# A change to a kernel

A Trainium2 kernel in raw Bass. Each change is traced through the code before it is run; then its result is given, and at the end why.

## The inputs

From the reference program:

~~~python
D_MODEL = 1024
BATCH = 1
SEQ = 512
DEPTH = 2
DEC_BATCH = 8
DEC_SEQ = 16
PAST_LEN = 256
CHUNK = 64
N_HEADS = 8
HEAD_DIM = 64
ATT_W = N_HEADS * HEAD_DIM
IDX_HEADS = 4
IDX_DIM = 64
TOPK_MAX = 256
CONV_W = 512
CONV_K = 3
D_FF = 2816
Q_BLOCK = 64
ROPE_THETA = 10000.0
EPS = 1e-6
NEG = -1e30
IDX_SCALE = (IDX_DIM ** -0.5) * (IDX_HEADS ** -0.5)
IN_SIZES = (ATT_W, ATT_W, ATT_W, IDX_HEADS * IDX_DIM, IDX_DIM, IDX_HEADS, CONV_W, CONV_W, CONV_W, 2 * D_MODEL)
W_IN_COLS = sum(IN_SIZES)
kernel_name = 'dsa_shortconv_macaron_stream_step'
_drawn_inputs = setup_inputs
def setup_inputs(seed: int = 0) -> dict:
    key = jax.random.key(seed)
    ks = jax.random.split(key, 20)
    f = jnp.float32
    def w(k, shape, fan_in):
        return jax.random.normal(k, shape, f) * (fan_in ** -0.5)
    def gain(k, shape):
        return 1.0 + 0.01 * jax.random.normal(k, shape, f)
    return {
        'x_prompt': jax.random.normal(ks[0], (BATCH, SEQ, D_MODEL), f),
        'x_sample': jax.random.normal(ks[1], (DEC_BATCH, DEC_SEQ, D_MODEL), f),
        'cache_k': jax.random.normal(ks[2], (DEPTH, DEC_BATCH, PAST_LEN, N_HEADS, HEAD_DIM), f),
        'cache_v': jax.random.normal(ks[3], (DEPTH, DEC_BATCH, PAST_LEN, N_HEADS, HEAD_DIM), f),
        'cache_kidx': jax.random.normal(ks[4], (DEPTH, DEC_BATCH, PAST_LEN, IDX_DIM), f),
        'state_conv': jax.random.normal(ks[5], (DEPTH, DEC_BATCH, CONV_K - 1, CONV_W), f),
        'ffn1_norm': gain(ks[6], (DEPTH, D_MODEL)),
        'ffn1_up': w(ks[7], (DEPTH, D_MODEL, 2 * D_FF), D_MODEL),
        'ffn1_down': w(ks[8], (DEPTH, D_FF, D_MODEL), D_FF),
        'mix_norm': gain(ks[9], (DEPTH, D_MODEL)),
        'w_in': w(ks[10], (DEPTH, D_MODEL, W_IN_COLS), D_MODEL),
        'conv_w': w(ks[11], (DEPTH, CONV_K, CONV_W), CONV_K),
        'w_branch': w(ks[12], (DEPTH, ATT_W + CONV_W, D_MODEL), ATT_W),
        'w_out': w(ks[13], (DEPTH, D_MODEL, D_MODEL), D_MODEL),
        'ffn2_norm': gain(ks[14], (DEPTH, D_MODEL)),
        'ffn2_up': w(ks[15], (DEPTH, D_MODEL, 2 * D_FF), D_MODEL),
        'ffn2_down': w(ks[16], (DEPTH, D_FF, D_MODEL), D_FF),
        'final_norm': gain(ks[17], (D_MODEL,)),
    }
def setup_inputs(seed=0):
    import zlib
    import numpy as np
    out = dict(_drawn_inputs(seed))
    spreads = {}
    factors = {'ffn1_norm': 4.025,
     'ffn2_norm': 51.784,
     'final_norm': 188.797,
     'mix_norm': 3.648,
     'cache_k': 3.185,
     'cache_v': 4.357}
    for name, (base, spread) in spreads.items():
        noise = np.random.default_rng([zlib.crc32(name.encode()), seed]).standard_normal(out[name].shape)
        drawn = base * np.exp(spread * noise) if base else spread * noise
        out[name] = __import__('jax').numpy.asarray(drawn.astype(out[name].dtype))
    for name, factor in factors.items():
        out[name] = (out[name] * factor).astype(out[name].dtype)
    return out
~~~

## The kernel

This version passes the check below. Parts that the changes do not touch are left out, as marked.

~~~python
from contextlib import ExitStack
import numpy as np
import concourse.bass as bass
from concourse import mybir
D_MODEL, SEQ, DEPTH, STREAMS, NEW, PAST = 1024, 512, 2, 8, 16, 256
HEADS, HD, ATT_W = 8, 64, 512
IDX_HEADS, CONV_W, D_FF = 4, 512, 2816
EPS = 1e-6
TOP_PROMPT = min(256, SEQ // 4)
TOP_STREAM = min(256, (PAST + NEW) // 4)
P = 128
T = SEQ + STREAMS * NEW
HALF = T // 2
KB = D_MODEL // P
TT = T // P
FB = D_FF // P
GROUPS = [8, 7, 7]
# ... lines 18 to 30 stand in the diff
NEG = -1e30
TAKEN = -3.0e38
MASK = -float(2 ** 100)
IDX_UNITS = [(t, h) for t in (3, 2, 1) for h in range(IDX_HEADS)] + [(4, h) for h in range(IDX_HEADS)]
IDX_COLS = {1: 2 * P, 2: 3 * P, 3: 4 * P, 4: PAST + P}
# ... lines 36 to 39 left out
for _b in range(STREAMS):
    ATT_UNITS.append(("stream", _b, 0))
    ATT_UNITS += [("prompt", (4 * _b + i) // HEADS, (4 * _b + i) % HEADS) for i in range(4)]
NU = len(ATT_UNITS)
GROUP_OF, _g = [], -1
for _kind, _, _h in ATT_UNITS:
    _g += 1 if _kind == "stream" or _h % 2 == 0 else 0
# ... lines 47 to 54 stand in the diff
    PIECES[_i * (NU + 1) // (LATE_CONV * KB)].append(divmod(_i, KB))
F = mybir.dt.float32
R = mybir.dt.float32r
B16 = mybir.dt.bfloat16
ALU = mybir.AluOpType
ACT = mybir.ActivationFunctionType
AX = mybir.AxisListType.X
def build(nc, wts, x_in, gains_in, cos_in, sin_in, ident_in, bmask_in, convw_in, state_in,
          kcache_in, vcache_in, kidx_in, y_out, k_out, v_out, ki_out, conv_out):
    ctx = ExitStack()
    with ctx:
        spot = [(nc.sbuf_base + 31) // 32 * 32]
        def at(name, shape, dt, offset):
            return nc.alloc_sbuf_tensor_at(name, shape, dt, offset=offset)
# ... lines 69 to 73 left out
        x, _ = new("x", [P, KB, T])
        h_hi, _ = new("h_hi", [P, KB, T], R)
        h_lo, _ = new("h_lo", [P, KB, T], R)
        g_hi, _ = new("g_hi", [P, KB, T], R)
        g_lo, _ = new("g_lo", [P, KB, T], R)
        w_raw, _ = new("w_raw", [P, 2, KB * P])
        w_hi, _ = new("w_hi", [P, 2, KB * P], R)
        w_lo, _ = new("w_lo", [P, 2, KB * P], R)
        m_hi, mix_at = new("m_hi", [P, KB, T], R)
        m_lo, _ = new("m_lo", [P, KB, T], R)
        part = 4 * T
        qT = at("qT", [P, AB, T], F, mix_at)
        kT = at("kT", [P, AB, T], F, mix_at + 4 * part)
        qiT = at("qiT", [P, 2, T], F, mix_at + 8 * part)
        kiT = at("kiT", [P, T], F, mix_at + 10 * part)
        v_sb = at("v_sb", [P, TT, ATT_W], F, mix_at + 11 * part)
        masks = at("masks", [P, 10 * P], B16, mix_at + 15 * part)
        cos_t, _ = new("cos_t", [P, T])
        sin_t, _ = new("sin_t", [P, T])
        r, _ = new("r", [P, T])
        sq, sq_at = new("sq", [P, T])
# ... lines 95 to 100 stand in the diff
        qi_diag = at("qi_diag", [P, 2, 4, P], F, cache_at + 12 * KB * P)
        assert 4 * 9 * P + 4 * SLOTS <= 8 * KB * P
        tmp, _ = new("tmp", [P, 3, T])
        prob, prob_at = new("prob", [P, 2, 4 * P])
        bmask_f = at("bmask_f", [P, P], F, prob_at)
        prob3 = at("prob3", [P, 4 * P], F, mix_at + 10 * part)
        pT = at("pT", [P, 2, 4 * P], F, mix_at + 8 * part)
        probs = [prob[:, 0, :], prob[:, 1, :], prob3[:, :]]
        s_mask, _ = new("s_mask", [P, IDX_COLS[4]], B16)
        bmask, _ = new("bmask", [P, P], B16)
        ident, _ = new("ident", [P, P])
        ident_b, _ = new("ident_b", [P, P], B16)
        spread, _ = new("spread", [P, 2, HEADS, NEW], B16)
        ones, _ = new("ones", [P, 1])
        gains, _ = new("gains", [P, (3 * DEPTH + 1) * KB])
        gain, _ = new("gain", [P, KB])
        convw, _ = new("convw", [P, CB, 3])
        state, _ = new("state", [P, CB, STREAMS, 2])
        tails, _ = new("tails", [P, CB, 2 + 2 * STREAMS])
        top8, _ = new("top8", [P, 4, 8])
        wi, _ = new("wi", [P, TT, IDX_HEADS])
        r_tok, _ = new("r_tok", [P, TT])
        neg_max, _ = new("neg_max", [P, 4])
        total, _ = new("total", [P, 4])
        inv, _ = new("inv", [P, 4])
        waited, _ = new("waited", [P, 1])
        lin = [ctx.enter_context(nc.psum_tensor(f"lin{i}", [P, 2, 512], F)) for i in range(2)]
# ... lines 128 to 133 stand in the diff
        def res(slot):
            return lin[slot][:, :, 0:HALF]
        def flat(slot):
            return lin[slot][:, :, :].rearrange("p a n -> p (a n)")
        class Signal:
            def __init__(self, name, per_layer, ahead=0):
                self.sem = ctx.enter_context(nc.semaphore(name))
                self.per_layer, self.ahead = per_layer, ahead
            def count(self, L, k):
                return L * self.per_layer + (k + self.ahead)
# ... lines 144 to 148 left out
        lo_ready = Signal("lo_ready", TILES)
        tile_done = Signal("tile_done", TILES)
        evacuated = Signal("evacuated", RESULTS, 2)
# ... lines 152 to 158 left out
        h_hi_done = Signal("h_hi_done", 3 * KB, KB)
        h_ready = Signal("h_ready", 3 * KB, KB)
        sum_done = Signal("sum_done", 3, 1)
        mean_done = Signal("mean_done", 3, 1)
# ... lines 163 to 173 stand in the diff
        idx_products = Signal("idx_products", 16)
        relu_done = Signal("relu_done", 16)
        idx_added = Signal("idx_added", 16)
        scores_ready = Signal("scores_ready", 1)
# ... lines 178 to 195 left out
        pv_done = Signal("pv_done", NU)
# ... lines 197 to 202 left out
        m_ready = Signal("m_ready", KB)
# ... lines 204 to 212 left out
        def _(sp):
            for s in range(2):
                sp.dma_start(w_raw[:, s, :], wts[s]).then_inc(raw_in[s], 16)
            with sp.Fori(0, ALL_TILES // 2) as i:
                for s in range(2):
                    sp.wait_ge(lo_ready.sem, 2 * i + (s + 1))
                    sp.dma_start(w_raw[:, s, :], wts[2 * i + (s + 2)]).then_inc(raw_in[s], 16)
        @block.gpsimd
        def _(pool):
            with pool.Fori(0, ALL_TILES // 2 + 1) as i:
                for s in range(2):
                    pool.wait_ge(hi_ready.sem, 2 * i + (s + 1))
                    nc.gpsimd.tensor_tensor(w_lo[:, s, :], w_raw[:, s, :], w_hi[:, s, :].bitcast(F),
                                            ALU.subtract).then_inc(lo_ready.sem, 1)
        @block.tensor
        def _(pe):
            def passes(out, s, c, rhs_hi, rhs_lo, first, last):
                whi, wlo = w_hi[:, s, c * P:(c + 1) * P], w_lo[:, s, c * P:(c + 1) * P]
                for n, (w, a) in enumerate(((whi, rhs_hi), (whi, rhs_lo), (wlo, rhs_hi))):
                    for half in range(2):
# ... lines 233 to 245 stand in the diff
                pe.wait_ge(evacuated.sem, evacuated.count(L, m - 1))
                pe.wait_ge(lo_ready.sem, lo_ready.count(L, n + 1))
                for c in range(KB):
                    if c == KB - 1:
                        sum_squares(L, p)
# ... lines 251 to 264 stand in the diff
                for half in range(2):
                    ins = nc.tensor.matmul(bank[:, 2 + half, 0:HALF], ones[:, 0:1].to_broadcast([P, P]),
                                           acc[:, half * HALF:(half + 1) * HALF], start=True, stop=True)
                ins.then_inc(sum_done.sem, 1)
# ... lines 269 to 288 left out
            def idx_unit(L, u):
                t, h = IDX_UNITS[u]
                out = bank[:, u % 4, :]
                lane = slice(64 * (h % 2), 64 * (h % 2) + 64)
                if u >= 4:
                    pe.wait_ge(relu_done.sem, relu_done.count(L, u - 3))
                if t < 4:
                    ins = nc.tensor.matmul(out[:, 0:IDX_COLS[t]], qiT[lane, h // 2, t * P:(t + 1) * P],
                                           kiT[lane, 0:IDX_COLS[t]], start=True, stop=True)
                else:
                    pe.wait_ge(qi_placed.sem, qi_placed.count(L, h + 1))
                    for pair in range(4):
                        nc.tensor.matmul(out[:, 0:PAST], qi_diag[:, h % 2, pair, :], ki_cache[:, pair, :],
                                         start=pair == 0, stop=pair == 3)
                    ins = nc.tensor.matmul(out[:, PAST:PAST + P], qiT[lane, h // 2, SEQ:T], kiT[lane, SEQ:T],
                                           start=True, stop=True)
                ins.then_inc(idx_products.sem, 1)
# ... lines 306 to 340 left out
            def weigh(L, u):
# ... lines 342 to 355 left out
                else:
                    lane = slice(64 * (h % 2), 64 * (h % 2) + 64)
                    for b in range(nb):
                        ins = nc.tensor.matmul(out[lane, 0:P], v_sb[:, b, h * HD:(h + 1) * HD],
                                               pT[:, u % 2, b * P:(b + 1) * P], start=b == 0, stop=b == nb - 1)
                ins.then_inc(pv_done.sem, 1)
            pe.wait_ge(ones_set, 1)
            with pe.Fori(0, DEPTH) as L:
# ... lines 364 to 401 stand in the diff
                pe.wait_ge(masks_ready.sem, masks_ready.count(L, 1))
                pe.wait_ge(evacuated.sem, evacuated.count(L, m))
                for step in range(NU + 3):
                    if step < NU:
                        logits(L, step)
                    for tile, c in PIECES[step]:
                        n, m = CONV_AT + EARLY_CONV + tile, CONV_RES + EARLY_CONV + tile
                        if c == 0:
                            pe.wait_ge(evacuated.sem, evacuated.count(L, m))
                            pe.wait_ge(lo_ready.sem, lo_ready.count(L, n + 1))
                        ins = passes(res(0), n % 2, c, h_hi[:, c, :], h_lo[:, c, :], c == 0, c == KB - 1)
                        if c == KB - 1:
                            ins.then_inc(tile_done.sem, 1)
# ... lines 415 to 418 left out
                with pe.Fori(0, KB // 2) as jj:
                    pe.wait_ge(o_kept.sem, o_kept.count(L, NG))
                    pe.wait_ge(evacuated.sem, evacuated.count(L, GATE_RES))
                    for j2 in range(2):
                        for s in range(2):
                            pe.wait_ge(evacuated.sem, evacuated.count(L, GATE_RES - 1 + 2 * j2 + s + 4 * jj))
                            ring = (3 * j2 + s) % 2
                            pe.wait_ge(lo_ready.sem, lo_ready.count(L, GATE_AT + 1 + 3 * j2 + s + 6 * jj))
                            for c in range(KB):
                                ins = passes(res(s), ring, c, h_hi[:, c, :], h_lo[:, c, :], c == 0, c == KB - 1)
                            ins.then_inc(tile_done.sem, 1)
                        ring = (3 * j2 + 2) % 2
                        pe.wait_ge(o_att_lo.sem, o_att_lo.count(L, AB))
                        pe.wait_ge(lo_ready.sem, lo_ready.count(L, GATE_AT + 3 + 3 * j2 + 6 * jj))
                        pe.wait_ge(mixed.sem, mixed.count(L, 3 * j2 + 6 * jj))
                        for part_ in range(2):
                            for c in range(AB):
                                b = part_ * AB + c
                                ins = passes(bank[:, 2 * part_:2 * part_ + 2, 0:HALF], ring, b,
# ... lines 438 to 446 stand in the diff
        def _(act):
            def split(L, k, i=0, step=2):
                s = k % 2
                act.wait_ge(tile_done.sem, L * TILES + (k - 1) + (step * i))
                act.wait_ge(raw_in[s], L * (8 * TILES) + 16 * (k // 2 + 1) + (8 * step) * i)
                nc.scalar.activation(w_hi[:, s, :], w_raw[:, s, :], ACT.Copy).then_inc(hi_ready.sem, 1)
# ... lines 453 to 457 left out
            def root(L, p):
                act.wait_ge(mean_done.sem, mean_done.count(L, p))
                nc.scalar.activation(tmp[:, 1, :], tmp[:, 0, :], ACT.Sqrt).then_inc(root_done.sem, 1)
            def closing(L, n0, m0, p):
                for j in range(KB):
                    split(L, n0 + j + 2)
                    def arrived():
                        if j:
                            act.wait_ge(acc_done.sem, acc_done.count(L, (p - 1) * KB + j))
                        act.wait_ge(evacuated.sem, evacuated.count(L, m0 + j + 1))
                    norm_block(j, arrived)
                root(L, p)
            def ffn(L, f, n0, m0):
                done = 0
                for g, nb in enumerate(GROUPS):
                    with act.Fori(0, nb) as i:
                        split(L, n0 + 2, i)
                        act.wait_ge(evacuated.sem, evacuated.count(L, m0 + 1 + 2 * i))
                        nc.scalar.activation(tmp[:, 1, :], tmp[:, 0, :], ACT.Silu).then_inc(silu_done.sem, 1)
                        split(L, n0 + 3, i)
                        act.wait_ge(evacuated.sem, evacuated.count(L, m0 + 2 + 2 * i))
                        nc.scalar.activation(g_hi[:, i, :], tmp[:, 2, :], ACT.Copy).then_inc(g_hi_done.sem, 1)
# ... lines 480 to 493 left out
            def place_qi(L, h):
                if h >= 2:
                    act.wait_ge(idx_products.sem, idx_products.count(L, 12 + h - 1))
                src = qiT[64 * (h % 2):64 * (h % 2) + 64, h // 2, SEQ:T].rearrange(
                    "p (pair par t) -> p pair par t", pair=4, par=2)
                for par in range(2):
                    dst = qi_diag[64 * par:64 * par + 64, h % 2, :, :].rearrange(
                        "p pair n -> p (pair n)")
                    dst = diagonal(dst, 16 * par, P + 2 * NEW, 4)
                    ins = nc.scalar.activation(dst, src[:, :, par, :], ACT.Copy)
                ins.then_inc(qi_placed.sem, 1)
            def load_cache(L, b):
                act.dma_start(caches[:, b % 2, 0, :], kcache_in[L, b]).then_inc(cache_in[b % 2].sem, 16)
                act.dma_start(caches[:, b % 2, 1, :], vcache_in[L, b]).then_inc(cache_in[b % 2].sem, 16)
            def place_q(L, b):
                if b >= 2:
                    act.wait_ge(logits_done.sem, logits_done.count(L, 5 * (b - 2) + 1))
                for par in range(2):
                    dst = q_diag[64 * par:64 * par + 64, b % 2, :, :].rearrange("p c n -> p (c n)")
                    dst = diagonal(dst, 16 * par, P + 2 * NEW, AB)
                    src = qT[64 * par:64 * par + 64, :, SEQ + NEW * b:SEQ + NEW * (b + 1)]
                    nc.scalar.activation(dst, src, ACT.Copy)
                nc.scalar.activation(spread[:, b % 2, :, :],
                                     ident_b[:, NEW * b:NEW * (b + 1)].unsqueeze(1).to_broadcast([P, HEADS, NEW]),
                                     ACT.Copy).then_inc(q_placed.sem, 1)
# ... lines 519 to 526 left out
            def take_turned(L, u):
                n = unit_columns(u)
                if u >= 2:
                    act.wait_ge(pv_done.sem, pv_done.count(L, u - 1))
                act.wait_ge(turned.sem, turned.count(L, u + 1))
                nc.scalar.activation(pT[:, u % 2, 0:n], turn_bank[:, 0:n], ACT.Copy).then_inc(pT_done.sem, 1)
# ... lines 533 to 535 left out
            for dst, src in ((ident[:, :], ident_in), (cos_t[:, :], cos_in), (sin_t[:, :], sin_in),
                             (bmask_f[:, :], bmask_in)):
                act.dma_start(dst, src).then_inc(consts_in, 16)
            for s in range(2):
                act.wait_ge(raw_in[s], 16)
                nc.scalar.activation(w_hi[:, s, :], w_raw[:, s, :], ACT.Copy).then_inc(hi_ready.sem, 1)
# ... lines 542 to 549 left out
            with act.Fori(0, DEPTH) as L:
                ffn(L, 0, FFN1_AT, 0)
                act.dma_start(convw[:, :, :], convw_in[L]).then_inc(layer_in.sem, 16)
                act.dma_start(state[:, :, :, :], state_in[L]).then_inc(layer_in.sem, 16)
                act.dma_start(ki_cache[:, :, :], kidx_in[L]).then_inc(layer_in.sem, 16)
                n = MIX_AT
                m = MIX_RES
                turns = 0
# ... lines 558 to 567 stand in the diff
                    ct, what = divmod(n - CONV_AT, 3)
                    if what == 1:
                        act.wait_ge(evacuated.sem, evacuated.count(L, m + 1))
                        nc.scalar.activation(tails[:, ct, 0:2], tmp[:, 1, SEQ - 2:SEQ], ACT.Copy)
                        nc.scalar.activation(
                            tails[:, ct, 2:].rearrange("p (b t) -> p b t", t=2),
                            tmp[:, 1, SEQ:T].rearrange("p (b t) -> p b t", t=NEW)[:, :, NEW - 2:NEW],
                            ACT.Copy).then_inc(tails_kept.sem, 1)
# ... lines 576 to 602 stand in the diff
                load_cache(L, 1)
                act.wait_ge(stored.sem, stored.count(L, 16))
                act.dma_start(k_out[L], kT[:, :, :]).then_inc(stored.sem, 16)
                act.dma_start(v_out[L], v_sb[:, :, :]).then_inc(stored.sem, 16)
                place_q(L, 0)
                for step in range(NU + 3):
                    if step < NU:
                        kind, b, _ = ATT_UNITS[step]
                        exps(L, step)
                        if kind == "stream" and b + 1 < STREAMS:
# ... lines 613 to 621 stand in the diff
                            conv_result(CONV_AT + EARLY_CONV + tile, CONV_RES + EARLY_CONV + tile)
                act.wait_ge(tails_kept.sem, tails_kept.count(L, CB))
                act.dma_start(conv_out[L], tails[:, :, :]).then_inc(tails_stored.sem, 16)
                act.wait_ge(o_kept.sem, o_kept.count(L, NG))
                for c in range(AB):
                    nc.scalar.activation(g_hi[:, c, :], qT[:, c, :], ACT.Copy).then_inc(o_att_hi.sem, 1)
                act.wait_ge(stored.sem, stored.count(L, 48))
                with act.Fori(0, KB // 2) as jj:
                    for j2 in range(2):
                        for s in range(2):
                            split(L, GATE_AT + 3 * j2 + s + 2, jj, 6)
                            act.wait_ge(evacuated.sem, evacuated.count(L, GATE_RES + 1 + 2 * j2 + s + 4 * jj))
                            nc.scalar.activation(tmp[:, s, :], tmp[:, s, :], ACT.Sigmoid).then_inc(gate_done.sem, 1)
                        split(L, GATE_AT + 3 * j2 + 4, jj, 6)
                        act.wait_ge(mixed.sem, mixed.count(L, 3 * j2 + 3 + 6 * jj))
                        nc.scalar.activation(m_hi[:, 2 * jj + j2, :], tmp[:, 2, :], ACT.Copy).then_inc(m_hi_done.sem, 1)
# ... lines 638 to 640 left out
            for j in range(KB):
                act.wait_ge(y_scaled, j + 1)
                act.dma_start(y_out[:, j * T:(j + 1) * T], x[:, j, :]).then_inc(y_stored, 16)
            act.wait_ge(y_stored, 16 * KB)
        @block.vector
        def _(dve):
            def leave(L, n, m, s, out, scaled_by, factor=None):
                dve.wait_ge(tile_done.sem, tile_done.count(L, n + 1))
# ... lines 649 to 653 left out
                ins.then_inc(evacuated.sem, 1)
# ... lines 655 to 689 left out
            def ffn(L, f, n0, m0):
                done = 0
                for g, nb in enumerate(GROUPS):
# ... lines 693 to 705 left out
                    if g < len(GROUPS) - 1:
                        with dve.Fori(0, KB // 2) as i:
                            for s in range(2):
                                dve.wait_ge(tile_done.sem, tile_done.count(L, n0 + s + 1 + 2 * i))
                                xb = x[:, 2 * i + s, :]
                                nc.vector.scalar_tensor_tensor(out=halves(xb), in0=res(s), scalar=0.5,
                                                               in1=halves(xb), op0=ALU.mult,
                                                               op1=ALU.add).then_inc(evacuated.sem, 1)
# ... lines 714 to 721 left out
            def add_head(L, u):
                t, h = IDX_UNITS[u]
                dve.wait_ge(relu_done.sem, relu_done.count(L, u + 1))
                part_ = prob[:, u % 2, 0:IDX_COLS[t]]
# ... lines 726 to 733 left out
            def choose_round(L, k):
                tiles = [t for t in (3, 2, 1, 4) if k < ROUNDS[t]]
                whole = {t: s_scores[:, :] if t == 4 else scores_of(t) for t in tiles}
                if k:
                    dve.wait_ge(top_taken.sem, top_taken.count(L, k))
                else:
                    dve.wait_ge(scores_ready.sem, scores_ready.count(L, 1))
                nc.vector.memset(waited[:, :], 0.0)
                for t in tiles:
                    ins = nc.vector.max(top8[:, t - 1, :], whole[t])
                ins.then_inc(top_found.sem, 1)
                dve.wait_ge(top_found.sem, top_found.count(L, k + 1))
                nc.vector.memset(waited[:, :], 0.0)
                for t in tiles:
                    ins = nc.vector.match_replace(whole[t], top8[:, t - 1, :], whole[t], TAKEN)
                ins.then_inc(top_taken.sem, 1)
            def masks_from_scores(L):
                dve.wait_ge(top_taken.sem, top_taken.count(L, NROUNDS))
                for t in (1, 2, 3):
                    at_ = t * (t + 1) * P // 2
                    nc.vector.tensor_scalar(masks[:, at_:at_ + IDX_COLS[t]], scores_of(t), -2e38, MASK,
                                            ALU.is_gt, ALU.mult)
                nc.vector.tensor_scalar(s_mask[:, :], scores_of(4), -2e38, MASK, ALU.is_gt,
                                        ALU.mult).then_inc(masks_ready.sem, 1)
                nc.vector.memset(q_diag[:, :, :, :], 0.0).then_inc(q_diag_cleared.sem, 1)
# ... lines 759 to 766 stand in the diff
            def convolve(L, ct):
                u, y = tmp[:, 1, :], tmp[:, 2, :]
                us = u[:, SEQ:T].rearrange("p (b t) -> p b t", t=NEW)
                ys = y[:, SEQ:T].rearrange("p (b t) -> p b t", t=NEW)
                w = [convw[:, ct, i:i + 1] for i in range(3)]
                st = state[:, ct, :, :]
                nc.vector.tensor_scalar(y, u, w[2], None, ALU.mult).then_inc(conv_step.sem, 1)
# ... lines 774 to 781 left out
                nc.vector.tensor_tensor(y, y, r[:, :], ALU.mult).then_inc(conv_step.sem, 1)
                dve.wait_ge(conv_step.sem, conv_step.count(L, 8 * ct + 8))
            def row_max(L, u):
                dve.wait_ge(logits_done.sem, logits_done.count(L, u + 1))
                nc.vector.tensor_reduce(out=neg_max[:, u % 3:u % 3 + 1], in_=logit_banks[u % 3][:, 0:unit_columns(u)],
                                        axis=AX, op=ALU.max, negate=True).then_inc(max_done.sem, 1)
            def normalise(L, u):
# ... lines 789 to 792 left out
                nc.vector.tensor_scalar(p_, p_, inv[:, u % 3:u % 3 + 1], None, ALU.mult).then_inc(prob_done.sem, 1)
            def keep_out(L, u):
                kind, a, h = ATT_UNITS[u]
                g = GROUP_OF[u]
                dve.wait_ge(pv_done.sem, pv_done.count(L, u + 1))
# ... lines 798 to 806 left out
            nc.vector.memset(ones[:, :], 1.0).then_inc(evacuated.sem, 1)
            nc.vector.memset(inv[:, :], 1.0).then_inc(evacuated.sem, 1)
            nc.vector.memset(neg_max[:, :], 0.0).then_inc(mixed.sem, 1)
            dve.wait_ge(evacuated.sem, 2)
# ... lines 811 to 819 left out
            nc.vector.tensor_copy(ident_b[:, :], ident[:, :]).then_inc(ident_in_place, 1)
            reciprocal_root(0, 0)
            with dve.Fori(0, DEPTH) as L:
# ... lines 823 to 825 left out
                nc.vector.memset(s_scores[:, PAST + P:SLOTS], -TAKEN).then_inc(diag_cleared.sem, 1)
                dve.wait_ge(diag_cleared.sem, diag_cleared.count(L, 1))
                nc.vector.memset(masks[0:64, 64:P], MASK)
                n, m = MIX_AT, MIX_RES
# ... lines 830 to 881 stand in the diff
                        if ct:
                            dve.wait_ge(o_conv_lo.sem, o_conv_lo.count(L, ct))
                        leave(L, n, m, s, tmp[:, 0, :], r[:, :])
                        dve.wait_ge(evacuated.sem, evacuated.count(L, m + 1))
                        nc.vector.tensor_tensor(tmp[:, 0, :], tmp[:, 0, :], r[:, :], ALU.mult).then_inc(cx_scaled.sem, 1)
                    elif what == 1:
                        if ct:
                            dve.wait_ge(tails_kept.sem, tails_kept.count(L, ct))
                        dve.wait_ge(tile_done.sem, tile_done.count(L, n + 1))
                        dve.wait_ge(cx_scaled.sem, cx_scaled.count(L, ct + 1))
                        nc.vector.tensor_tensor(halves(tmp[:, 1, :]), res(s), halves(tmp[:, 0, :]),
                                                ALU.mult).then_inc(evacuated.sem, 1)
                        dve.wait_ge(evacuated.sem, evacuated.count(L, m + 1))
                        convolve(L, ct)
                    else:
                        leave(L, n, m, s, tmp[:, 0, :], tmp[:, 2, :])
                        dve.wait_ge(o_conv_hi.sem, o_conv_hi.count(L, ct + 1))
# ... lines 899 to 905 stand in the diff
                        k += 1
                    if k == NROUNDS:
                        k += 1
                        masks_from_scores(L)
                for step in range(NU + 4):
                    if step < NU:
# ... lines 912 to 923 left out
                with dve.Fori(0, KB // 2) as jj:
                    for j2 in range(2):
# ... lines 926 to 928 left out
                        dve.wait_ge(tile_done.sem, tile_done.count(L, GATE_AT + 3 * j2 + 3 + 6 * jj))
                        nc.vector.tensor_tensor(halves(tmp[:, 0, :]), bank[:, 0:2, 0:HALF], halves(tmp[:, 0, :]),
                                                ALU.mult).then_inc(mixed.sem, 1)
                        nc.vector.tensor_tensor(halves(tmp[:, 1, :]), bank[:, 2:4, 0:HALF], halves(tmp[:, 1, :]),
                                                ALU.mult).then_inc(mixed.sem, 1)
                        dve.wait_ge(mixed.sem, mixed.count(L, 3 * j2 + 2 + 6 * jj))
                        nc.vector.tensor_tensor(tmp[:, 2, :], tmp[:, 0, :], tmp[:, 1, :], ALU.add).then_inc(mixed.sem, 1)
                        dve.wait_ge(m_hi_done.sem, m_hi_done.count(L, j2 + 1 + 2 * jj))
                        nc.vector.tensor_tensor(m_lo[:, 2 * jj + j2, :], tmp[:, 2, :],
                                                m_hi[:, 2 * jj + j2, :].bitcast(F), ALU.subtract).then_inc(m_ready.sem, 1)
# ... lines 939 to 941 left out
            for j in range(KB):
                nc.vector.scalar_tensor_tensor(out=x[:, j, :], in0=x[:, j, :], scalar=gain[:, j:j + 1], in1=r[:, :],
                                               op0=ALU.mult, op1=ALU.mult).then_inc(y_scaled, 1)
def unit_columns(u):
    kind, a, _ = ATT_UNITS[u]
# ... lines 947 to 949 left out
def kernel(x_prompt, x_sample, cache_k, cache_v, cache_kidx, state_conv, ffn1_norm, ffn1_up, ffn1_down,
# ... lines 951 to 959 left out
    def blocks(w):
# ... lines 961 to 963 left out
    def put(w):
        nonlocal n
        b = blocks(w)
        wts[n, :, :b.shape[1]] = b
        n += 1
    def put_ffn(up, down):
        f0 = 0
        for nb in GROUPS:
# ... lines 972 to 974 left out
            for j in range(KB):
                put(down[f0 * P:(f0 + nb) * P, j * P:(j + 1) * P])
            f0 += nb
    for L in range(DEPTH):
        put_ffn(a["ffn1_up"][L], a["ffn1_down"][L])
        sizes = (ATT_W, ATT_W, ATT_W, 256, 64, IDX_HEADS, CONV_W, CONV_W, CONV_W, D_MODEL, D_MODEL)
        q, k, v, qi, ki, w_idx, cb, cc, cx, ga, gb = np.split(a["w_in"][L], np.cumsum(sizes)[:-1], axis=1)
# ... lines 982 to 992 stand in the diff
            put(cols(cb, j))
        for j in range(KB):
            put(cols(ga, j))
            put(cols(gb, j))
            put(cols(a["w_branch"][L], j))
# ... lines 998 to 1003 left out
    for L in range(DEPTH):
        norms += [a["ffn1_norm"][L], a["mix_norm"][L], a["ffn2_norm"][L]]
    norms.append(a["final_norm"])
    half = HD // 2
# ... lines 1008 to 1036 left out
        args.append(nc.dram_tensor(name, v_.shape, F, kind="ExternalInput").ap())
    for name, shape in outs.items():
        args.append(nc.dram_tensor(name, shape, F, kind="ExternalOutput").ap())
# ... lines 1040 to 1052 left out
~~~

## The check

Each version is built for the chip and then run in the instruction-level simulator with its race detector on. The run must end, and the outputs must be finite and agree with the reference within bounds. A version can fail by a data race, a semaphore race, a deadlock, NaN or inf, wrong values, a read of memory that it has not written, or a refusal by the build. The simulator fills memory that was never written with NaN and refuses most reads of bytes that still belong to an earlier tile.

## Change 1, to the kernel above

~~~diff
--- before.py
+++ after.py
@@ -18,13 +18,15 @@
 AB = ATT_W // P
 CB = CONV_W // P
 FFN_TILES = 2 * FB + KB * len(GROUPS)
-PROJ = 2 + 1 + 1 + AB + AB + AB + 3 * CB
+Q_AT, K_AT, V_AT = 3, 3 + AB + 1, 3 + 2 * AB + 1
+PROJ = V_AT + KB // 2 + 3 * CB
+PROJ_RES = 3 + 2 * AB + 3 + 3 * CB
 MIX_TILES = PROJ + 3 * KB + KB
 FFN1_AT, MIX_AT, FFN2_AT = 0, FFN_TILES, FFN_TILES + MIX_TILES
 GATE_AT = MIX_AT + PROJ
 OUT_AT = GATE_AT + 3 * KB
 TILES = 2 * FFN_TILES + MIX_TILES
-MIX_RES, GATE_RES = FFN_TILES, FFN_TILES + PROJ
+MIX_RES, GATE_RES = FFN_TILES, FFN_TILES + PROJ_RES
 OUT_RES, FFN2_RES = GATE_RES + 2 * KB, GATE_RES + 3 * KB
 RESULTS = FFN2_RES + FFN_TILES
 ALL_TILES = DEPTH * TILES
@@ -47,8 +49,10 @@
     GROUP_OF.append(_g)
 LAST_OF = [u for u in range(NU) if u == NU - 1 or GROUP_OF[u + 1] != GROUP_OF[u]]
 NG = len(LAST_OF)
-CONV_AT, CONV_RES = MIX_AT + 4 + 3 * AB, MIX_RES + 4 + 3 * AB
+CONV_AT, CONV_RES = GATE_AT - 3 * CB, GATE_RES - 3 * CB
+assert TILES % 2 == RESULTS % 2 == MIX_AT % 2 == MIX_RES % 2 == CONV_AT % 2 == CONV_RES % 2 == 0
 EARLY_CONV = 6
+BEFORE_V = 6
 LATE_CONV = 3 * CB - EARLY_CONV
 PIECES = [[] for _ in range(NU + 3)]
 for _i in range(LATE_CONV * KB):
@@ -95,6 +99,7 @@
         acc, _ = new("acc", [P, T])
         q_diag = at("q_diag", [P, 2, AB, P], F, sq_at)
         caches, cache_at = new("caches", [P, 2, 2, KB * P])
+        wiT = at("wiT", [P, T], F, cache_at)
         scores = at("scores", [P, 9 * P], F, cache_at)
         s_scores = at("s_scores", [P, SLOTS], F, cache_at + 4 * 9 * P)
         ki_cache = at("ki_cache", [P, 4, PAST], F, cache_at + 8 * KB * P)
@@ -128,6 +133,7 @@
         bank = ctx.enter_context(nc.psum_tensor("bank", [P, 4, 512], F))
         logit_banks = [bank[:, 0, :], bank[:, 1, :], lin[1][:, 1, :]]
         turn_bank = bank[:, 2, :]
+        value_banks = [lin[1][:, 0, :]] + [bank[:, i, :] for i in range(4)]
         out_banks = [bank[:, 3, :], lin[1][:, 0, :]]
         def halves(ap):
             return ap.rearrange("p (a n) -> p a n", a=2)
@@ -163,11 +169,11 @@
         root_done = Signal("root_done", 3, 1)
         newton = Signal("newton", 15, 5)
         turned_r = Signal("turned_r", 1)
-        r_tok_done = Signal("r_tok_done", 1)
+        r_tok_done = Signal("r_tok_done", 2)
+        wi_copied = Signal("wi_copied", 1)
         swapped = Signal("swapped", 11)
         sin_done = Signal("sin_done", 11)
         roped = Signal("roped", 11)
-        wi_done = Signal("wi_done", 1)
         layer_in = Signal("layer_in", 48)
         diag_cleared = Signal("diag_cleared", 1)
         qi_placed = Signal("qi_placed", IDX_HEADS)
@@ -233,13 +239,16 @@
                         ins = nc.tensor.matmul(out[:, half, :], w, a[:, half * HALF:(half + 1) * HALF],
                                                start=first and n == 0, stop=last and n == 2)
                 return ins
-            def linear(L, n, m, s, hi, lo, blocks=KB, before_last=None):
+            def linear(L, n, m, s, hi, lo, blocks=KB, before_last=None, out=None, after_block=None):
+                out = res(s) if out is None else out
                 pe.wait_ge(evacuated.sem, evacuated.count(L, m - 1))
                 pe.wait_ge(lo_ready.sem, lo_ready.count(L, n + 1))
                 for c in range(blocks):
                     if before_last and c == blocks - 1:
                         before_last()
-                    ins = passes(res(s), s, c, hi[:, c, :], lo[:, c, :], c == 0, c == blocks - 1)
+                    ins = passes(out, s, c, hi[:, c, :], lo[:, c, :], c == 0, c == blocks - 1)
+                    if after_block:
+                        after_block()
                 ins.then_inc(tile_done.sem, 1)
             def first_linear(L, n, m, p):
                 s = n % 2
@@ -251,14 +260,16 @@
                     pe.wait_ge(h_ready.sem, h_ready.count(L, (p - 1) * KB + c + 1))
                     ins = passes(res(m % 2), s, c, h_hi[:, c, :], h_lo[:, c, :], c == 0, c == KB - 1)
                 ins.then_inc(tile_done.sem, 1)
-            def token_major(L, n, s, slot, width, out):
-                for t in range(TT):
-                    for c in range(KB):
-                        w = [z[:, s, c * width:(c + 1) * width] for z in (w_hi, w_lo)]
-                        tok = [z[:, c, t * P:(t + 1) * P] for z in (h_hi, h_lo)]
+            def value_tile(L, j):
+                n = MIX_AT + V_AT + j
+                pe.wait_ge(lo_ready.sem, lo_ready.count(L, n + 1))
+                for c in range(2):
+                    w = [z[:, n % 2, c * ATT_W:(c + 1) * ATT_W] for z in (w_hi, w_lo)]
+                    for t in range(TT):
+                        tok = [z[:, 2 * j + c, t * P:(t + 1) * P] for z in (h_hi, h_lo)]
                         for i, (a, b) in enumerate(((0, 0), (0, 1), (1, 0))):
-                            ins = nc.tensor.matmul(out(t), tok[a], w[b], start=c == 0 and i == 0,
-                                                   stop=c == KB - 1 and i == 2)
+                            ins = nc.tensor.matmul(value_banks[t], tok[a], w[b], start=j == c == i == 0,
+                                                   stop=2 * j + c == KB - 1 and i == 2)
                 ins.then_inc(tile_done.sem, 1)
             def sum_squares(L, p):
                 pe.wait_ge(acc_done.sem, acc_done.count(L, p * KB))
@@ -364,38 +375,46 @@
                 ffn(L, 0, FFN1_AT, 0)
                 first_linear(L, MIX_AT, MIX_RES, 1)
                 n, m = MIX_AT + 1, MIX_RES + 1
-                def proj():
+                units = iter(range(len(IDX_UNITS)))
+                def proj(after_block=None):
                     nonlocal n, m
-                    linear(L, n, m, n % 2, h_hi, h_lo)
+                    linear(L, n, m, n % 2, h_hi, h_lo, out=res(m % 2), after_block=after_block)
                     n, m = n + 1, m + 1
+                def next_unit():
+                    idx_unit(L, next(units))
                 proj()
                 proj()
+                pe.wait_ge(evacuated.sem, evacuated.count(L, m - 1))
+                for part_ in range(2):
+                    pe.wait_ge(lo_ready.sem, lo_ready.count(L, n + 1))
+                    for c in range(KB // 2):
+                        b = KB // 2 * part_ + c
+                        ins = passes(res(m % 2), n % 2, c, h_hi[:, b, :], h_lo[:, b, :], b == 0, b == KB - 1)
+                    ins.then_inc(tile_done.sem, 1)
+                    n += 1
+                m += 1
+                pe.wait_ge(wi_copied.sem, wi_copied.count(L, 1))
                 pe.wait_ge(newton.sem, newton.count(L, 5))
                 for t in range(TT):
-                    ins = nc.tensor.matmul(bank[:, 1, t:t + 1], r[0:1, t * P:(t + 1) * P], ones[0:1, 0:1],
-                                           start=True, stop=True)
+                    nc.tensor.matmul(bank[:, 1, t:t + 1], r[0:1, t * P:(t + 1) * P], ones[0:1, 0:1],
+                                     start=True, stop=True)
+                for t in range(TT):
+                    ins = nc.tensor.transpose(bank[:, 2, 8 + IDX_HEADS * t:8 + IDX_HEADS * (t + 1)],
+                                              wiT[64:64 + IDX_HEADS, t * P:(t + 1) * P],
+                                              ident[64:64 + IDX_HEADS, 64:64 + IDX_HEADS])
                 ins.then_inc(turned_r.sem, 1)
+                pe.wait_ge(roped.sem, roped.count(L, 3))
+                pe.wait_ge(r_tok_done.sem, r_tok_done.count(L, 2))
+                proj(next_unit)
+                pe.wait_ge(layer_in.sem, layer_in.count(L, 48))
+                proj(next_unit)
+                for _ in range(1 + AB):
+                    proj()
+                pe.wait_ge(relu_done.sem, relu_done.count(L, len(IDX_UNITS)))
                 pe.wait_ge(evacuated.sem, evacuated.count(L, m - 1))
-                pe.wait_ge(lo_ready.sem, lo_ready.count(L, n + 1))
-                token_major(L, n, n % 2, n % 2, IDX_HEADS,
-                            lambda t: flat(1)[:, t * IDX_HEADS:(t + 1) * IDX_HEADS])
-                n, m = n + 1, m + 1
-                proj()
-                pe.wait_ge(roped.sem, roped.count(L, 3))
-                pe.wait_ge(r_tok_done.sem, r_tok_done.count(L, 1))
-                for u in range(8):
-                    idx_unit(L, u)
-                proj()
-                pe.wait_ge(layer_in.sem, layer_in.count(L, 48))
-                for u in range(8, 16):
-                    idx_unit(L, u)
-                for _ in range(2 + AB):
-                    proj()
-                for j in range(AB):
-                    pe.wait_ge(evacuated.sem, evacuated.count(L, m - 1))
-                    pe.wait_ge(lo_ready.sem, lo_ready.count(L, n + 1))
-                    token_major(L, n, n % 2, n % 2, P, lambda t: flat(n % 2)[:, t * P:(t + 1) * P])
-                    n, m = n + 1, m + 1
+                for j in range(KB // 2):
+                    value_tile(L, j)
+                n, m = n + KB // 2, m + 3
                 for _ in range(EARLY_CONV):
                     proj()
                 pe.wait_ge(ident_in_place, 1)
@@ -438,9 +457,12 @@
                                              g_hi[:, b, :], g_lo[:, b, :], c == 0, c == AB - 1)
                         ins.then_inc(tile_done.sem, 1)
                 with pe.Fori(0, KB // 2) as i:
-                    pe.wait_ge(m_ready.sem, m_ready.count(L, KB))
+                    pe.wait_ge(m_ready.sem, m_ready.count(L, KB - 1))
+                    def last_sum():
+                        pe.wait_ge(m_ready.sem, m_ready.count(L, KB))
                     for s in range(2):
-                        linear(L, OUT_AT + s + 2 * i, OUT_RES + s + 2 * i, s, m_hi, m_lo)
+                        linear(L, OUT_AT + s + 2 * i, OUT_RES + s + 2 * i, s, m_hi, m_lo,
+                               before_last=last_sum if s == 0 else None)
                 ffn(L, 1, FFN2_AT, FFN2_RES)
             sum_squares(DEPTH, 0)
         @block.scalar
@@ -558,10 +580,15 @@
                 def swap_halves():
                     nonlocal turns
                     act.wait_ge(evacuated.sem, evacuated.count(L, m + 1))
+                    ki = turns == 2
                     for quarter in range(4):
                         to = 32 * (quarter ^ 1)
-                        ins = nc.scalar.activation(tmp[to:to + 32, 1, :], tmp[32 * quarter:32 * quarter + 32, 0, :],
-                                                   ACT.Copy)
+                        src = tmp[32 * (quarter % 2 if ki else quarter):, 0, :][0:32, :]
+                        ins = nc.scalar.activation(tmp[to:to + 32, 1, :], src, ACT.Copy)
+                    if ki:
+                        nc.scalar.activation(wiT[64:64 + IDX_HEADS, :], tmp[64:64 + IDX_HEADS, 0, :],
+                                             ACT.Copy).then_inc(wi_copied.sem, 1)
+                        ins = nc.scalar.activation(tmp[64:P, 2, :], tmp[0:64, 0, :], ACT.Copy)
                     ins.then_inc(swapped.sem, 1)
                     turns += 1
                 def conv_result(n, m):
@@ -576,27 +603,33 @@
                     if what == 2:
                         act.wait_ge(evacuated.sem, evacuated.count(L, m + 1))
                         nc.scalar.activation(g_hi[:, AB + ct, :], tmp[:, 0, :], ACT.Copy).then_inc(o_conv_hi.sem, 1)
-                for what in ["rope"] * 3 + ["wi"] + ["rope"] * (2 * AB) + ["v"] * AB + ["conv"] * EARLY_CONV:
-                    split(L, n + 2)
-                    if what == "rope":
-                        swap_halves()
-                    if n == MIX_AT + 4:
+                def turn_of(n):
+                    if n == MIX_AT + Q_AT + 2:
                         for u in range(8):
                             relu(L, u)
-                    if n == MIX_AT + 5:
+                    if n == MIX_AT + Q_AT + 3:
                         act.wait_ge(diag_cleared.sem, diag_cleared.count(L, 1))
+                        place_qi(L, 0)
+                        place_qi(L, 1)
                         for u in range(8, 12):
                             relu(L, u)
-                        place_qi(L, 0)
-                        place_qi(L, 1)
                         for h in range(IDX_HEADS):
                             relu(L, 12 + h)
                             if h + 2 < IDX_HEADS:
                                 place_qi(L, h + 2)
                         act.dma_start(ki_out[L], kiT[0:64, :]).then_inc(stored.sem, 16)
+                for what in (["rope"] * 3 + ["half", "rope"] + ["rope"] * (2 * AB - 1) + ["v"] * (KB // 2)
+                             + ["conv"] * EARLY_CONV):
+                    turn_of(n)
+                    split(L, n + 2)
+                    if what == "rope":
+                        swap_halves()
                     if what == "conv":
                         conv_result(n, m)
-                    n, m = n + 1, m + 1
+                    n += 1
+                    m += {"rope": 1, "conv": 1, "half": 0, "v": 0}[what]
+                    if n == MIX_AT + V_AT + KB // 2:
+                        m += 3
                 act.wait_ge(masks_ready.sem, masks_ready.count(L, 1))
                 load_cache(L, 0)
                 act.wait_ge(q_diag_cleared.sem, q_diag_cleared.count(L, 1))
@@ -613,9 +646,9 @@
                             place_q(L, b + 1)
                     if 0 <= step - 2 < NU:
                         take_turned(L, step - 2)
-                    if step % 5 == 4 and 1 <= step // 5 < STREAMS - 1:
-                        act.wait_ge(pv_done.sem, pv_done.count(L, 5 * (step // 5 - 1) + 1))
-                        load_cache(L, step // 5 + 1)
+                    if step % 5 == 4 and step // 5 + 2 < STREAMS:
+                        act.wait_ge(pv_done.sem, pv_done.count(L, 5 * (step // 5) + 1))
+                        load_cache(L, step // 5 + 2)
                     for tile, c in PIECES[step]:
                         if c == KB - 1:
                             split(L, CONV_AT + EARLY_CONV + tile + 2)
@@ -759,8 +792,12 @@
             def rope_result(L, n, m, s, out, turns, factor=None):
                 leave(L, n, m, s, tmp[:, 0, :], r[:, :], factor)
                 dve.wait_ge(evacuated.sem, evacuated.count(L, m + 1))
-                nc.vector.tensor_tensor(out, tmp[:, 0, :], cos_t[:, :], ALU.mult)
+                ki = turns == 2
+                rows = slice(0, 64) if ki else slice(0, P)
+                nc.vector.tensor_tensor(out[rows, :], tmp[rows, 0, :], cos_t[rows, :], ALU.mult)
                 dve.wait_ge(swapped.sem, swapped.count(L, turns + 1))
+                if ki:
+                    nc.vector.tensor_tensor(out[64:P, :], tmp[64:P, 2, :], cos_t[64:P, :], ALU.mult)
                 nc.vector.tensor_tensor(tmp[:, 1, :], tmp[:, 1, :], sin_t[:, :], ALU.mult).then_inc(sin_done.sem, 1)
                 dve.wait_ge(sin_done.sem, sin_done.count(L, turns + 1))
                 nc.vector.tensor_tensor(out, out, tmp[:, 1, :], ALU.add).then_inc(roped.sem, 1)
@@ -830,52 +867,49 @@
                 turns = 0
                 def rope_next(out, factor=None):
                     nonlocal n, m, turns
-                    rope_result(L, n, m, n % 2, out, turns, factor)
+                    rope_result(L, n, m, m % 2, out, turns, factor)
                     n, m, turns = n + 1, m + 1, turns + 1
                 dve.wait_ge(newton.sem, newton.count(L, 5))
                 rope_next(qiT[:, 0, :])
                 rope_next(qiT[:, 1, :])
                 rope_next(kiT[:, :])
+                n += 1
+                rope_next(qT[:, 0, :], HD ** -0.5)
                 dve.wait_ge(turned_r.sem, turned_r.count(L, 1))
                 nc.vector.tensor_copy(r_tok[:, :], bank[:, 1, 0:TT]).then_inc(r_tok_done.sem, 1)
-                dve.wait_ge(r_tok_done.sem, r_tok_done.count(L, 1))
-                dve.wait_ge(tile_done.sem, tile_done.count(L, n + 1))
-                nc.vector.scalar_tensor_tensor(
-                    out=wi[:, :, :], in0=flat(1)[:, 0:TT * IDX_HEADS].rearrange("p (t h) -> p t h", t=TT),
-                    scalar=(64 ** -0.5) * (IDX_HEADS ** -0.5),
-                    in1=r_tok[:, :].unsqueeze(2).to_broadcast([P, TT, IDX_HEADS]),
-                    op0=ALU.mult, op1=ALU.mult).then_inc(evacuated.sem, 1)
-                n, m = n + 1, m + 1
-                rope_next(qT[:, 0, :], HD ** -0.5)
+                nc.vector.tensor_scalar(
+                    wi[:, :, :], bank[:, 2, 8:8 + TT * IDX_HEADS].rearrange("p (t h) -> p t h", t=TT),
+                    (64 ** -0.5) * (IDX_HEADS ** -0.5), None, ALU.mult).then_inc(r_tok_done.sem, 1)
+                dve.wait_ge(r_tok_done.sem, r_tok_done.count(L, 2))
                 for u in range(8):
                     add_head(L, u)
                 rope_next(qT[:, 1, :], HD ** -0.5)
                 for u in range(8, 16):
                     add_head(L, u)
+                rope_next(qT[:, 2, :], HD ** -0.5)
                 dve.wait_ge(idx_added.sem, idx_added.count(L, 16))
                 for t in (1, 2, 3):
                     nc.vector.memset(scores_of(t)[0:64, IDX_COLS[t] - 64:IDX_COLS[t]], NEG)
                 own = s_scores[:, PAST:PAST + P]
                 nc.vector.tensor_tensor(own, own, bmask[:, :], ALU.add).then_inc(scores_ready.sem, 1)
                 k = 0
-                for c in range(2, AB):
-                    rope_next(qT[:, c, :], HD ** -0.5)
-                    choose_round(L, k)
-                    k += 1
+                rope_next(qT[:, 3, :], HD ** -0.5)
+                choose_round(L, k)
+                k += 1
                 for c in range(AB):
                     rope_next(kT[:, c, :])
                     choose_round(L, k)
                     k += 1
-                for c in range(AB):
-                    dve.wait_ge(tile_done.sem, tile_done.count(L, n + 1))
-                    nc.vector.tensor_tensor(v_sb[:, :, c * P:(c + 1) * P],
-                                            flat(n % 2)[:, 0:TT * P].rearrange("p (t f) -> p t f", t=TT),
-                                            r_tok[:, :].unsqueeze(2).to_broadcast([P, TT, P]),
-                                            ALU.mult).then_inc(evacuated.sem, 1)
-                    n, m = n + 1, m + 1
-                    for _ in range(2):
-                        choose_round(L, k)
-                        k += 1
+                for _ in range(BEFORE_V):
+                    choose_round(L, k)
+                    k += 1
+                n += KB // 2
+                dve.wait_ge(tile_done.sem, tile_done.count(L, n))
+                for t in range(TT):
+                    ins = nc.vector.tensor_scalar(v_sb[:, t, :], value_banks[t], r_tok[:, t:t + 1], None, ALU.mult)
+                    if t in (0, 1, TT - 1):
+                        ins.then_inc(evacuated.sem, 1)
+                m += 3
                 def conv_result(n, m, s):
                     ct, what = divmod(n - CONV_AT, 3)
                     if what == 0:
@@ -899,7 +933,7 @@
                         nc.vector.tensor_tensor(g_lo[:, AB + ct, :], tmp[:, 0, :], g_hi[:, AB + ct, :].bitcast(F),
                                                 ALU.subtract).then_inc(o_conv_lo.sem, 1)
                 for _ in range(EARLY_CONV):
-                    conv_result(n, m, n % 2)
+                    conv_result(n, m, m % 2)
                     n, m = n + 1, m + 1
                     if k < NROUNDS:
                         choose_round(L, k)
@@ -982,11 +1016,15 @@
         cols = lambda w, j: w[:, j * P:(j + 1) * P]
         put(cols(qi, 0))
         put(cols(qi, 1))
-        put(np.concatenate([ki, ki], axis=1))
-        put(w_idx)
-        for w in (q, k, v):
-            for j in range(AB):
-                put(cols(w, j))
+        put(np.concatenate([ki, w_idx, np.zeros((D_MODEL, P - HD - IDX_HEADS), f32)], axis=1))
+        put(cols(q, 0)[:D_MODEL // 2])
+        put(cols(q, 0)[D_MODEL // 2:])
+        for j in range(1, AB):
+            put(cols(q, j))
+        for j in range(AB):
+            put(cols(k, j))
+        for j in range(KB // 2):
+            put(v[2 * j * P:2 * (j + 1) * P])
         for j in range(CB):
             put(cols(cx, j))
             put(cols(cc, j))
~~~

### Trace

1. Hunks in order.
 - Constants: `Q_AT, K_AT, V_AT`, `PROJ`, new `PROJ_RES`, and the bases derived from them.
 - `wiT` at `cache_at`; `value_banks` = bank 0 of `lin[1]` plus the four banks of `bank`.
 - Signals: `r_tok_done` counts 2 per layer, `wi_copied` is new, `wi_done` goes.
 - PE: `linear` gains `out` and `after_block`; `value_tile` replaces `token_major`; q0 comes in two half tiles; index units interleave with projections; `last_sum` in the output projection.
 - ACT: ki turn and `wiT` copy, `turn_of`, earlier `load_cache`.
 - DVE: ki rope, `wi` from bank 2, reordered rounds, v evacuated in five instructions.
 - Host: packing of ki with w_idx, q0 halves, v in row pairs.

2. Counts. AB = 4, so Q_AT = 3, K_AT = 8, V_AT = 12 and PROJ = 12+4+12 = 28, the same as the old 4+12+12. The host puts 2+1+2+3+4+4+12 = 28. PROJ_RES = 3+8+3+12 = 26. DVE increments `evacuated` for 3 index ropes, 8 q/k ropes, v at t = 0, 1, 4, and 12 conv results: 26. FFN_TILES = 68, TILES = 196, GATE_RES = 94, RESULTS = 186, CONV_AT = 84, CONV_RES = 82. All parities in the new assert are even.

3. Does each engine keep the same n and m? After the ki tile n = 3, m = 3 (relative). PE runs halves n = 3 and 4 with m = 3 into `res(1)`, `start` at b = 0 and `stop` at b = 7. DVE does `n += 1`, so `leave` waits for tile 4 and reads `res(m % 2)` = `res(1)`. ACT handles "half" with m unchanged and swaps at n = 4, m = 3. At conv every engine holds n = 16, m = 14, matching CONV_RES - MIX_RES = 14.

4. ki turn. Quarters write 32←0, 0←32, 96←0, 64←32, so the rotated copy fills both lanes from rows 0 to 63. `tmp[64:P, 2, :]` receives rows 0 to 63 of `tmp[:, 0, :]`. The `swapped` increment sits on that last ACT instruction, and DVE waits for it before reading `tmp[64:P, 2, :]`. Both DVE inputs start at partition 64, the same quadrant. Could the q0 `leave` overwrite `tmp[64:68, 0]` before `wiT` is copied? That copy precedes the signalled instruction on ACT's FIFO, and DVE has passed `swapped` by then.

5. `wiT` storage: 2560 bytes at `cache_at`, under `scores` (4608 bytes). The early `s_scores` memset starts at +4608, clear of it. First `add_head` writes `scores` after DVE waits `turned_r`, which the last transpose raises, so reads are finished. In layer 1 the ACT write comes after ACT waited `o_kept` for layer 0, which implies all `pv_done` reads of the caches. Only rows 64 to 67 are read, and these are written.

6. Transposes. Input [4,128] at partition 64, identity `ident[64:68, 64:68]`, output [128,4] in fp32 of bank 2, columns 8 to 27. `pe.wait_ge(ident_in_place, 1)` stands later, after the early conv tiles; is `ident` then read unordered in layer 0? DVE executes `tensor_copy(ident_b, ident)` before its layer loop, so it has already waited for the constants, and PE waits `newton` 5 of layer 0, raised by DVE afterwards. Ordered transitively; the constants wait itself is in left-out lines.

7. Row tiles: the r matmuls use row 0 into bank 1, the transposes row 64 into bank 2. The Trainium skill's PSUM page says different row tiles must not write one bank at once; here the banks differ. DVE reads both banks after `turned_r`, and PE writes them again only after `r_tok_done` 2.

8. `wi` value: `leave` multiplies by r, so only the constant remains, and that is what the `tensor_scalar` applies. The (t h) layout matches the column packing 4t+h.

9. Interleaved units. Tile 5 (m = 4) issues units 0 to 7; unit 4 waits relu 1. ACT's `turn_of` at n = 5 runs relus 0 to 7 before `split(7)`; tile 5 needs `split(5)`, made at n = 3. DVE is in `add_head(0..7)`, having finished rope q0. Tile 6 needs `split(6)`, made at n = 4; unit 12 needs `qi_placed` 1, issued first in `turn_of` at n = 6, and relu 9 follows. `place_qi(h+2)` waits for product 12+h, already issued by PE before unit 14+h. DVE's q1 rope needs the swap at n = 5, which precedes `turn_of` at n = 6. No cycle. Units write `bank`, the accumulations `lin`, so no group's bits are cleared.

10. Value tiles. Before them PE waits relu 16 (banks 0 to 3 read out) and `evacuated.count(L, 10)` = 12, meaning result 9, the last in `lin[1]`, is out. Result 10 lies in `lin[0]`, untouched. Each bank gets 512 fp32, 2 KiB. `start=j == c == i == 0` is true once per bank, `stop` at block 7. Five separate banks hold five open groups, so no zero region is shared. Weight slice c*512 covers [256,512] packed to 1024 columns; `blocks` is left out, but the down slices already use variable row counts and the old w_idx tile a width other than 128.

11. v evacuation. DVE waits for tile 15, then reads all banks. Counts reach 13 after k3, then 14, 15, 16. Conv m = 14 waits 15 and writes `lin[0]`, free since 13. Conv m = 15 waits 16, so `lin[1]` bank 0 is drained. Attention waits a later count. Every v instruction has one PSUM input and an SBUF pointer scalar, and `r_tok` was waited for.

12. Rounds: 1+4+6 = 11, then up to 6 beside early conv. TOP_PROMPT = 128 makes 16 rounds at 8 a round; k reaches 16 at the fifth conv, where the masks are made.

13. `load_cache`: at step 4, stream 2 replaces stream 0 after `pv_done` 1; at step 29, stream 7 waits pv 26, unit 25 being stream 5. Six loads as before. Could ACT block PE? Both loops end at NU+3, so weigh lags at most 3: unit 5s is weighed by PE step 5s+3, needing ACT only through that step. PE waited the full 32 of the slot earlier, so increments of two loads do not mix. The body of `weigh` is partly left out.

14. `last_sum`: blocks 0 to 6 need m_ready 7; block 7 waits 8 for s = 0, and s = 1 follows on the same queue. `evacuated(m - 1)` frees the target bank.

15. Forecast: no fault found. The riskiest new access is the value accumulation over banks just used by index scores and `lin[1]`; `pe.wait_ge(relu_done.sem, relu_done.count(L, len(IDX_UNITS)))` and the `evacuated` wait after it close it. Residual risk lies in left-out lines. A pass is expected.

Verdict before the run: it passes the check (chance of passing: 84 in 100).

### Result

The version passed the check.

## Why change 1 passed

A near version failed with a data race:

~~~text
PsumBankConflict: PSUM bank conflict (core 0): PE WRITE(bank) and the earlier PE WRITE(bank) both use PSUM bank 5, partitions 0-31, and nothing orders them: the earlier instruction is PE instruction #3369 and engine PE is only synchronized with PE instructions through #3316. PSUM collision: two Tensor Engine matmuls from different row tiles (stationary operands at SBUF partitions 0 and 64, tiling mode 32x128) write the same PSUM bank quadrant (partitions 0-127 and 0-127) without ordering. The PE array runs different row tiles of one tiling mode concurrently; on trn2 this is NRT error 1004 (PSUM_COLLISION) at 4 or more fp32 columns per matmul and silently wrong sums at 1-2 columns.
[cut]
~~~

From that version to this one:

~~~diff
--- before.py
+++ after.py
@@ -394,11 +394,11 @@
                     n += 1
                 m += 1
+                pe.wait_ge(wi_copied.sem, wi_copied.count(L, 1))
                 pe.wait_ge(newton.sem, newton.count(L, 5))
                 for t in range(TT):
                     nc.tensor.matmul(bank[:, 1, t:t + 1], r[0:1, t * P:(t + 1) * P], ones[0:1, 0:1],
                                      start=True, stop=True)
-                pe.wait_ge(wi_copied.sem, wi_copied.count(L, 1))
                 for t in range(TT):
-                    ins = nc.tensor.transpose(bank[:, 1, 8 + IDX_HEADS * t:8 + IDX_HEADS * (t + 1)],
+                    ins = nc.tensor.transpose(bank[:, 2, 8 + IDX_HEADS * t:8 + IDX_HEADS * (t + 1)],
                                               wiT[64:64 + IDX_HEADS, t * P:(t + 1) * P],
                                               ident[64:64 + IDX_HEADS, 64:64 + IDX_HEADS])
@@ -879,5 +879,5 @@
                 nc.vector.tensor_copy(r_tok[:, :], bank[:, 1, 0:TT]).then_inc(r_tok_done.sem, 1)
                 nc.vector.tensor_scalar(
-                    wi[:, :, :], bank[:, 1, 8:8 + TT * IDX_HEADS].rearrange("p (t h) -> p t h", t=TT),
+                    wi[:, :, :], bank[:, 2, 8:8 + TT * IDX_HEADS].rearrange("p (t h) -> p t h", t=TT),
                     (64 ** -0.5) * (IDX_HEADS ** -0.5), None, ALU.mult).then_inc(r_tok_done.sem, 1)
                 dve.wait_ge(r_tok_done.sem, r_tok_done.count(L, 2))
~~~

The riskiest place is the pair of tiny PE groups before `turned_r`. The r matmuls take `r[0:1, ...]` and `ones[0:1, 0:1]`, row tile 0. The transposes take `wiT[64:64 + IDX_HEADS, ...]`, row tile 64. Both write all 128 partitions, so all four quadrants.

In the near version both wrote `bank[:, 1, ...]`, in disjoint columns. The message reports two PE writes of `bank`, both in PSUM bank 5, from stationary operands at partitions 0 and 64, unordered. It names no source line, but in the printed code only an r matmul (one row) and a transpose (four rows) fit tiling mode 32x128 in that bank, since the index units' operands span 64 or 128 partitions. `lin` holds four banks, so `bank[:, 1]` as bank 5 fits.

The near version had the `wi_copied` wait between the groups. ACT raises that semaphore without waiting for the r matmuls, so it does not order the transposes after them. Here `bank[:, 2, 8 + IDX_HEADS * t:...]` puts the transposes in another bank, and DVE reads `bank[:, 2, 8:8 + TT * IDX_HEADS]` to match. The deciding rule is in the message and the Trainium skill's PSUM page: different row tiles of one tiling mode may not write one bank quadrant at once, and software must keep them apart.

The index units cannot reuse either bank early: PE first waits `r_tok_done.count(L, 2)`, raised after both DVE reads.

On a chip. No chip run of this version is shown, and a pass in the simulator leaves that open.

The trace in hindsight. The forecast was right. Step 7 decided it: row 0 writes bank 1, row 64 writes bank 2, and `r_tok_done` guards the reuse. The separate banks are the very property the near version lacked. One detail of step 5 is false: the early memset does not start at +4608, where `s_scores` starts, but at its column `PAST + P`, 1536 bytes further; it is clear of `wiT` all the same. Recounted: 28 tiles and 26 results in the projections, 2560 bytes for `wiT`, columns 8 to 27, six cache loads. Step 13 rests on left-out parts of `weigh` and the `cache_in` waits, step 10 on the unseen `blocks`, step 12 on the unseen `ROUNDS`; the pass settles these for the simulator only. Step 15 named the value accumulation as riskiest, while the near run failed at the transposes; its reasons for the value banks still hold.

To carry over. Disjoint columns, or a wait on another engine's unrelated result, do not separate them.
